# A change to a kernel

A Trainium2 kernel in Tile. Each change is traced through the code before it is run; then its result is given, and at the end why.

## The inputs

From the reference program:

~~~python
D_MODEL = 1024
BATCH = 1
SEQ = 256
DEPTH = 2
D_FF = 2816
EPS = 1e-6
Q_BLOCK = 128
NEG_INF = -1e30
MLA_HEADS = 8
MLA_NOPE_DIM = 64
MLA_ROPE_DIM = 32
MLA_V_DIM = 64
MLA_Q_RANK = 256
MLA_KV_RANK = 128
ROPE_BASE = 10000.0
DIFF_HEADS = 8
DIFF_HEAD_DIM = 32
POOL_WINDOWS = (2, 4, 8, 16)
POOL_GROUP = 128
POOL_WIDTH = POOL_GROUP * len(POOL_WINDOWS)
N_BRANCH = 3
BRANCH_WIDTH = 512
DIFF_QK = DIFF_HEADS * 2 * DIFF_HEAD_DIM
DIFF_V = DIFF_HEADS * 2 * DIFF_HEAD_DIM
GATE_WIDTH = N_BRANCH * D_MODEL
IN_SPLITS = (MLA_Q_RANK, MLA_KV_RANK, MLA_ROPE_DIM, DIFF_QK, DIFF_QK, DIFF_V, POOL_WIDTH, GATE_WIDTH)
IN_WIDTH = sum(IN_SPLITS)
HEAD_DIM = 64
D_PLE = 256
ATTN_Q_HEADS = 8
ATTN_KV_HEADS = 2
ATTN_GROUP = ATTN_Q_HEADS // ATTN_KV_HEADS
WINDOW = 128
ROPE_THETA = 500000.0
ROPE_DIM = HEAD_DIM // 4
MLSTM_HEADS = 4
MLSTM_CHUNK = 64
MLSTM_CONV = 4
GATE_CAP = 15.0
RWKV_HEADS = 4
RWKV_W_RANK = 64
RWKV_A_RANK = 64
RWKV_G_RANK = 128
RWKV_GN_EPS = 64e-5
def setup_inputs(seed=0):
    out = dict(first_inputs(seed))
    for name, value in second_inputs(seed + 1).items():
        if name != "x":
            out[name + "_2"] = value
    return out
def setup_inputs(seed=0):
    import zlib
    import numpy as np
    out = dict(_drawn_inputs(seed))
    spreads = {}
    factors = {'ffn1_norm': 2.886,
     'mla_q_norm': 8.0,
     'mla_kv_norm': 7.595,
     'diff_subln': 3.265,
     'pool_b': 3.71,
     'ffn2_norm': 3.968,
     'attn_sinks_2': 4.088,
     'mlstm_i_bias_2': 64.0,
     'rwkv_k_k_2': 34.408,
     'rwkv_ln_b_2': 8.0,
     'ln_ffn2_post_2': 3.016,
     'ln_ple_pre_2': 4.111}
    for name, (base, spread) in spreads.items():
        noise = np.random.default_rng([zlib.crc32(name.encode()), seed]).standard_normal(out[name].shape)
        drawn = base * np.exp(spread * noise) if base else spread * noise
        out[name] = __import__('jax').numpy.asarray(drawn.astype(out[name].dtype))
    for name, factor in factors.items():
        out[name] = (out[name] * factor).astype(out[name].dtype)
    return out
~~~

## The kernel

This version passes the check below. Parts that the changes do not touch are left out, as marked.

~~~python
import math
from contextlib import ExitStack, contextmanager
import numpy as np
import concourse.bass as bass
from concourse import mybir
F32 = mybir.dt.float32
F32R = mybir.dt.float32r
I32 = mybir.dt.int32
BF16 = mybir.dt.bfloat16
BF16_NP = mybir.dt.np(BF16)
AF = mybir.ActivationFunctionType
ALU = mybir.AluOpType
AX = mybir.AxisListType
PSUM = bass.MemoryType.PSUM
P = 128
T = 256
D = 1024
DFF = 2816
DEPTH = 2
CH = 2048
# ... lines 21 to 23 left out
EPS = 1e-6
# ... lines 25 to 58 left out
def layout(inp):
# ... lines 60 to 90 left out
    pair = [h for i in range(4) for h in (i, i + 4)]
    wq = w[:, :, :512].reshape(DEPTH, D, 8, 64)[:, :, pair].reshape(DEPTH, D, 512)
# ... lines 93 to 146 left out
    up = (p[None, :] > p[:, None]).astype(np.float32)
# ... lines 148 to 163 left out
    for q in range(P):
        if q % 64 < 8:
            rot[q + 8, q] = -1.0
        elif q % 64 < 16:
# ... lines 168 to 170 left out
    c["icnt"] = np.broadcast_to(np.concatenate([1.0 / np.minimum(t + 1, wd) for wd in (2, 4, 8, 16)]), (P, 64))
# ... lines 172 to 176 left out
    d["cst"] = np.ascontiguousarray(
        np.concatenate([np.asarray(c[n], np.float32) for n, _ in _const_names()], axis=1))
    d["msk"] = np.ascontiguousarray(
        np.concatenate([np.asarray(m[n]) for n, _ in _mask_names()], axis=1).astype(BF16_NP))
    return d
def two(b):
    return b.rearrange("p (a t) -> p a t", a=2)
def four(b):
    return b.rearrange("p (a t) -> p a t", a=4)
def bc(x, n):
    return x.unsqueeze(1).to_broadcast([x.shape[0], n, x.shape[1]])
class Net:
    def __init__(s, tc, ctx, A):
        s.tc, s.nc, s.A, s.n, s.tags = tc, tc.nc, A, 0, {}
# ... lines 191 to 198 stand in the diff
        s.moff, nm = _offsets(_mask_names())
        s.x = s.tile([P, 8, T], "x")
# ... lines 201 to 208 stand in the diff
        s.mhalf = s.tile([P, 16], "mhalf")
        nc.vector.memset(s.mhalf, -0.5)
    @contextmanager
    def phase(s, name, sb, ps):
        s.n += 1
        with s.tc.tile_pool(name=f"{name}_{s.n}", bufs=1, reuse_waits="tile") as a, \
                s.tc.tile_pool(name=f"{name}p_{s.n}", bufs=1, space=PSUM, reuse_waits="tile") as b:
            old = s.tags
            s.tags = {**old, **{t: (a, n) for t, n in sb.items()}, **{t: (b, n) for t, n in ps.items()}}
            yield
            s.tags = old
    def tile(s, shape, tag, dt=F32):
        s.n += 1
        pool, bufs = s.tags[tag]
        return pool.tile(shape, dt, tag=tag, name=f"{tag}_{s.n}", bufs=bufs)
    def t2(s, tag, dt=F32):
        return s.tile([P, 2, T], tag, dt)
    def ps(s, tag):
        return s.tile([P, 512], tag)
    def v(s, name, k=0, n=1):
        o, w = s.voff[name]
        return s.vec[:, o + k:o + k + n]
    def c(s, name, lo=0, hi=None):
        o, w = s.coff[name]
        return s.cst[:, o + lo:o + (w if hi is None else hi)]
# ... lines 234 to 263 stand in the diff
        for k in range(8):
# ... lines 265 to 280 stand in the diff
        s.nc.vector.tensor_scalar(v, ss, 1.0 / dim, eps, op0=ALU.mult, op1=ALU.add)
        s.nc.gpsimd.tensor_tensor(r, v, s.mhalf[:, :n], op=ALU.pow)
        return r, v
    def colsum(s, sq):
        b = s.ps("st")
        for h in range(2):
# ... lines 287 to 300 stand in the diff
        if gain is None:
            nc.scalar.activation(hi, src, AF.Copy)
            nc.vector.tensor_tensor(lo, src, hi.bitcast(F32), op=ALU.subtract)
# ... lines 304 to 309 stand in the diff
    def quad(w, i):
        if i not in w.ts:
            w.ts[i] = w.s.tile([P, min(4, w.n - 4 * i), T], w.tag, w.dt)
# ... lines 313 to 315 left out
    def pair(w, b):
        return w.quad(b // 2)[:, (b % 2) * 2:(b % 2) * 2 + 2]
class Act:
    def __init__(a, s, n, tag="act"):
        a.hi, a.lo = Wide(s, n, tag, F32R), Wide(s, n, tag, F32R)
    def __getitem__(a, k):
        return a.hi[k], a.lo[k]
class Norm:
    def __init__(n, s, gain):
        n.s, n.gain = s, gain
        n.act = Act(s, 8)
        n.acc = None
    def tile(n, k):
        if n.gain:
            n.s.split(*n.act[k], n.s.x[:, k], n.s.v(n.gain, k))
    def squares(n, b):
        s = n.s
        nc = s.nc
        sq = s.t2("sq")
        nc.scalar.activation(sq, s.x[:, 2 * b:2 * b + 2], AF.Square)
        if n.acc is not None:
            nc.vector.tensor_tensor(sq, n.acc, sq, op=ALU.add)
        n.acc = sq
    def step(n, b):
        n.tile(2 * b)
        n.tile(2 * b + 1)
        n.squares(b)
    def finish(n):
        s = n.s
        t = s.tile([P, T], "csum")
# ... lines 346 to 405 stand in the diff
        nc.vector.tensor_tensor(ga, two(g), bc(rb, 2), op=ALU.mult)
        nc.scalar.activation(ga, ga, AF.Silu)
        if j:
            u, = s.gemm([wu[j]], act, ("up",))
        nc.vector.tensor_tensor(ga, two(u), ga, op=ALU.mult)
        h = (s.t2("hh", F32R), s.t2("hl", F32R))
        s.split(h[0], h[1], ga)
        if prev is not None:
# ... lines 414 to 432 stand in the diff
    pi_ = s.tile([P, T], "row", I32)
    nc.scalar.dma_start(out=pi_, in_=pos_ap.to_broadcast([P, T]))
    ang, k, r = s.tile([P, T], "row"), s.tile([P, T], "row"), s.tile([P, T], "row")
# ... lines 436 to 441 left out
    c2 = float(np.float32(round((2 * math.pi - c1) * 2.0 ** 21) / 2.0 ** 21))
    c3 = float(np.float32(2 * math.pi - c1 - c2))
# ... lines 444 to 448 left out
    sin, cos = s.tile([P, T], "cs"), s.tile([P, T], "cs")
# ... lines 450 to 454 left out
def distances(s, pos_ap):
    nc = s.nc
    pk, pq = s.tile([P, T], "row", I32), s.tile([P, 2], "posq", I32)
    nc.scalar.dma_start(out=pk, in_=pos_ap.to_broadcast([P, T]))
    nc.scalar.dma_start(out=pq, in_=pos_ap.rearrange("o (h p) -> (o p) h", p=P))
    hk, lk = s.tile([P, T], "row"), s.tile([P, T], "row")
    hq, lq = s.tile([P, 2], "v2"), s.tile([P, 2], "r2")
    for src, hi, lo in ((pk, hk, lk), (pq, hq, lq)):
        sh = s.tile([P, T], "row", I32)[:, :src.shape[1]]
# ... lines 464 to 468 left out
    for h, o in ((1, slice(0, 256)), (0, slice(256, 384))):
        ks = slice(0, 256) if h else slice(0, 128)
        t = s.tile([P, T], "row")[:, ks]
# ... lines 472 to 476 left out
SMX = dict(mx=3, sm=3, rs=3)
# ... lines 478 to 485 left out
def transposed(s, blocks):
    nc = s.nc
    b = s.ps("PT")
    for i, a in enumerate(blocks):
        nc.tensor.transpose(b[:, i * P:(i + 1) * P], a, s.c("ident"))
    t = s.tile([P, len(blocks) * P], "pT")
    nc.scalar.activation(t, b[:, :len(blocks) * P], AF.Copy)
    return t
def mix_a(s, nrm, l, nxt):
    with s.phase("ma", dict(th=6, y=4, qk=4, cc=4, sc=3, pT=2, qm=2, lam=3, o8=2, **SMX),
                 dict(S=2, PT=2, O=1)):
        _mix_a(s, nrm, l, nxt)
# ... lines 498 to 510 stand in the diff
    cqa = (s.t2("pT", F32R), s.t2("pT", F32R))
    for k in range(2):
        s.split(cqa[0][:, k], cqa[1][:, k], cq[:, k], s.v(f"a_qn_{l}", k))
    cka = (s.tile([P, T], "row", F32R), s.tile([P, T], "row", F32R))
    s.split(cka[0], cka[1], ckv, s.v(f"a_kvn_{l}"))
    sq = s.t2("sc")
    nc.scalar.activation(sq, cq, AF.Square)
    sq1 = s.tile([P, T], "row")
    nc.vector.tensor_tensor(sq1, sq[:, 0], sq[:, 1], op=ALU.add)
    rq, _ = s.rstd(s.colsum(sq1), 2, 256)
    sq2 = s.tile([P, T], "row")
    nc.scalar.activation(sq2, ckv, AF.Square)
    rk, _ = s.rstd(s.colsum(sq2), 2, P)
    rqb, rkb = s.spread(rq, 96 ** -0.5), s.spread(rk)
    pin = s.tile([P, 4, T], "th")
    for j in range(2):
        b, = s.gemm([A["a_win"][l, 6 + j]], act)
        nc.vector.tensor_tensor(pin[:, 2 * j:2 * j + 2], two(b), r2, op=ALU.mult)
    wq, = s.weights([A["a_wuq"][l]], 2 * 768)
    qT, kT = Wide(s, 8, "qk"), Wide(s, 8, "qk")
    cos, sin = s.cs1
    for c in range(3):
        b = s.ps("S")
# ... lines 534 to 540 stand in the diff
                    nc.vector.tensor_tensor(qT[4 * c + 2 * j + e][:64], b[e * 64:e * 64 + 64, j * T:(j + 1) * T],
                                            rqb[e * 64:e * 64 + 64], op=ALU.mult)
        else:
            qr = s.t2("sc")
            nc.vector.tensor_tensor(qr, two(b), bc(rqb, 2), op=ALU.mult)
            br = s.ps("PT")
            nc.tensor.matmul(br, lhsT=s.c("rot"), rhs=qr.rearrange("p a t -> p (a t)"), start=True, stop=True)
            qs = s.t2("sc")
            nc.vector.tensor_tensor(qs, two(br), bc(sin, 2), op=ALU.mult)
            nc.vector.tensor_tensor(qr, qr, bc(cos, 2), op=ALU.mult)
            for h in range(8):
                e = slice(32 * (h % 4), 32 * (h % 4) + 32)
# ... lines 553 to 555 left out
    ks = s.tile([32, T], "row")
    nc.vector.tensor_tensor(ks, bkr[:32, :T], sin[:32], op=ALU.mult)
    nc.vector.tensor_tensor(kr, kr, cos[:32], op=ALU.mult)
# ... lines 559 to 570 stand in the diff
                                        rkb[e * 64:e * 64 + 64], op=ALU.mult)
# ... lines 572 to 578 stand in the diff
    aa = [s.tile([P, 4, T], "th"), s.tile([P, 4, T], "th")]
    pq = Act(s, 4, "th")
    cur = pin
    for st in range(4):
        sh = 1 << st
        dst = aa[st % 2]
        nc.vector.tensor_tensor(dst[:, st:, sh:], cur[:, st:, sh:], cur[:, st:, :T - sh], op=ALU.add)
        nc.vector.tensor_copy(dst[:, st:, :sh], cur[:, st:, :sh])
        m = s.tile([P, T], "row")
        nc.vector.scalar_tensor_tensor(m[:, 16:], dst[:, st, 16:], 0.5 / sh, pin[:, st, 16:], op0=ALU.mult, op1=ALU.subtract)
        nc.vector.tensor_tensor(m[:, :16], dst[:, st, :16], s.c("icnt", 16 * st, 16 * st + 16), op=ALU.mult)
        nc.vector.tensor_tensor(m[:, :16], m[:, :16], pin[:, st, :16], op=ALU.subtract)
        s.split(*pq[st], m)
        cur = dst
    for c in range(2):
# ... lines 594 to 600 stand in the diff
            nc.vector.tensor_scalar(y, b[:, j * T:(j + 1) * T], s.v(f"a_pb_{l}", g), s.v(f"a_ps_{l}", g),
                                    op0=ALU.add, op1=ALU.mult)
            s.split(*yp[g], y)
    dqk = Wide(s, 8, "cc")
    vd = []
    def proj(j):
        if j < 4:
            b, = s.gemm([A["a_win"][l, j]], act)
            nc.vector.scalar_tensor_tensor(dqk.pair(j), two(b), 32 ** -0.5 if j < 2 else 1.0, r2, op0=ALU.mult, op1=ALU.mult)
        else:
            if not vd:
                vd.append(s.tile([P, 2, 512], "cc"))
            b = s.gemm_t(A["a_win"][l, j], act)
            for h in range(2):
                nc.scalar.activation(vd[0][:, h, (j - 4) * T:(j - 3) * T], b[:, h * T:(h + 1) * T], AF.Copy,
                                     scale=nrm.r[:, h:h + 1])
    th = Wide(s, 24, "th")
    def gate(i):
        b, = s.gemm([A["a_win"][l, 8 + i]], act)
        g = th.pair(i)
        nc.vector.tensor_tensor(g, two(b), r2, op=ALU.mult)
        nc.scalar.activation(g, g, AF.Tanh, scale=0.5)
    def mla(qt):
        nk = P * (qt + 1)
        ob = s.ps("O")
        for pr in range(4):
# ... lines 627 to 636 left out
            pt = transposed(s, [sc[:, e, j * P:(j + 1) * P] for e in range(2) for j in range(qt + 1)])
# ... lines 638 to 650 left out
    lb = s.ps("st")
    nc.tensor.matmul(lb[:, :2], lhsT=s.c("ones")[:32], rhs=lp[:32], start=True, stop=True)
# ... lines 653 to 656 left out
    def diff(qt):
# ... lines 658 to 660 left out
        for j in range(4):
# ... lines 662 to 664 left out
            for e in range(2):
# ... lines 666 to 676 left out
                pt = transposed(s, [sc[:, 0, i * P:(i + 1) * P] for i in range(qt + 1)])
# ... lines 678 to 680 left out
                if hd == 7:
# ... lines 682 to 686 left out
                    r, _ = s.rstd(ss, 8, 64, tv="o8", tr="o8")
# ... lines 688 to 690 left out
                    for i in range(4):
                        nc.tensor.transpose(tb[:, i * P:(i + 1) * P], of[:, i * P:(i + 1) * P], s.c("ident"))
                    ts = slice(qt * P, (qt + 1) * P)
                    s.split(yd.hi.quad(0)[:, :, ts], yd.lo.quad(0)[:, :, ts], four(tb), nlam[:, 1:2])
# ... lines 695 to 704 left out
    for i in range(12):
        gate(i)
        for _ in range(2 if i % 2 == 0 else 1):
            next(it, None)
    for _ in it:
# ... lines 710 to 712 left out
    for n, y in ((2, yp), (0, ym), (1, yd)):
        for hf in range(2):
            w, = s.weights([A["a_wbr"][l, hf * 3 + n]])
# ... lines 716 to 722 stand in the diff
                if n == 2:
                    nc.vector.scalar_tensor_tensor(m, g, 1.0, two(bs[i]), op0=ALU.add, op1=ALU.mult)
                else:
                    t = s.t2("sc")
                    nc.vector.scalar_tensor_tensor(t, g, 1.0, two(bs[i]), op0=ALU.add, op1=ALU.mult)
                    nc.vector.tensor_tensor(m, m, t, op=ALU.add)
                if n == 1:
                    s.split(ma.hi.pair(2 * hf + i), ma.lo.pair(2 * hf + i), m, 0.5)
    def add(b, ps):
        xs = s.x[:, 2 * b:2 * b + 2]
        nc.vector.tensor_tensor(xs, xs, two(ps), op=ALU.add)
        nxt.step(b)
    b0, b1 = s.gemm([A["a_wout"][l, 0], A["a_wout"][l, 1]], ma)
    add(0, b0)
    add(1, b1)
    for j in (2, 3):
# ... lines 739 to 745 stand in the diff
    def shift(j, b):
        u, d = s.t2("ud"), s.t2("ud")
        nc.vector.tensor_tensor(u, two(b), r2, op=ALU.mult)
# ... lines 749 to 751 left out
            nc.vector.scalar_tensor_tensor(U[2 * j + i], d[:, i], s.v(f"b_mu_{l}", 2 * j + i), u[:, i], op0=ALU.mult, op1=ALU.add)
    half, omk, gam = s.tile([P, 4], "half"), s.tile([P, 2], "omk"), s.tile([P, 2, 4], "gam")
# ... lines 754 to 760 stand in the diff
    tw, sg = s.tile([P, T], "row"), s.tile([P, T], "sg")
    nc.scalar.activation(tw[:64], U[6][:64], AF.Tanh)
    nc.scalar.activation(tw[64:], U[6][64:], AF.Copy)
    nc.scalar.activation(sg, U[7], AF.Tanh, scale=0.5)
    nc.vector.tensor_scalar(sg, sg, 1.0, None, op0=ALU.add)
    yield
    bw, ba = s.ps("rw"), s.ps("rw")
# ... lines 768 to 770 left out
    lw, a = s.t2("el"), s.t2("el")
    for j in range(2):
        nc.scalar.activation(lw[:, j], bw[:, j * T:(j + 1) * T], AF.Tanh, bias=half[:, j:j + 1], scale=0.5)
        nc.scalar.activation(a[:, j], ba[:, j * T:(j + 1) * T], AF.Tanh, bias=half[:, 2 + j:3 + j], scale=0.5)
# ... lines 775 to 782 left out
    Ei, Ep = s.t2("el"), s.t2("el")
    nc.scalar.activation(Ei, L, AF.Exp, scale=-1.0)
    ep4, l4, e4 = (x.rearrange("p a (c t) -> p a c t", c=4) for x in (Ep, L, E))
    nc.vector.memset(ep4[:, :, :, 0:1], 1.0)
    for j in range(2):
        nc.scalar.activation(ep4[:, j, :, 1:], l4[:, j, :, :63], AF.Exp)
# ... lines 789 to 795 stand in the diff
        kc = s.v(f"b_kk_{l}", j)
        nc.scalar.activation(sq[:, j], U[2 + j], AF.Square, scale=kc)
        nc.vector.tensor_scalar(kk[:, j], U[2 + j], kc, None, op0=ALU.mult)
    bs = s.ps("st")
    for h in range(2):
        for j in range(2):
            nc.tensor.matmul(bs[:, (2 * h + j) * 2:(2 * h + j) * 2 + 2], lhsT=sq[:, j, h * P:(h + 1) * P], rhs=s.c("m2"),
                             start=True, stop=True)
    v8, rn = s.tile([P, 8], "t8"), s.tile([P, 8], "t8")
    nc.vector.tensor_scalar(v8, bs[:, :8], 1e-24, None, op0=ALU.max)
    nc.gpsimd.tensor_tensor(rn, v8, s.mhalf[:, :8], op=ALU.pow)
    yield
    bn = s.ps("rw")
    rx = s.tile([P, 8, 64], "ud")
    nc.vector.tensor_copy(rx, rn.unsqueeze(2).to_broadcast([P, 8, 64]))
    rxf = rx.rearrange("p a d -> p (a d)")
    for j in range(2):
        for h in range(2):
            q = (2 * h + j) * 2
            nc.tensor.matmul(bn[:, j * T + h * P:j * T + (h + 1) * P],
                             lhsT=rxf[:, q * 64:(q + 2) * 64], rhs=s.c("ident"), start=True, stop=True)
    k2 = s.t2("el")
# ... lines 818 to 820 left out
    nc.vector.tensor_tensor(kk, kk, two(bn), op=ALU.mult)
# ... lines 822 to 824 left out
    nc.vector.tensor_tensor(kk, kk, a, op=ALU.mult)
# ... lines 826 to 837 left out
    bb = s.ps("rw")
# ... lines 839 to 842 left out
    bg = s.ps("rw")
# ... lines 844 to 848 left out
        b = s.ps("rw")
        for h in range(2):
            for j in range(2):
                nc.tensor.transpose(b[:, (2 * h + j) * P:(2 * h + j + 1) * P], f(j, h), s.c("ident"))
# ... lines 853 to 857 left out
    for h in range(2):
        for j in range(2):
            for e in range(2):
                u = 4 * h + 2 * j + e
                b = s.ps("rw")
# ... lines 863 to 865 left out
                if u % 2 == 0:
                    un.append(s.tile([P, 2, 512], "ra"))
# ... lines 868 to 879 left out
        nc.vector.tensor_tensor(X[:, o], X[:, o], nb4(s.c("ident")), op=ALU.add)
        b = s.ps("rw")
        for i in range(4):
            nc.tensor.transpose(b[:, i * P:(i + 1) * P], X[:, 4 * h + i], s.c("ident"))
# ... lines 884 to 887 left out
    for st in range(5):
        for h in range(2):
            o = slice(4 * h, 4 * h + 4)
            b = s.ps("rw")
# ... lines 892 to 899 left out
                b = s.ps("rw")
# ... lines 901 to 904 left out
            b = s.ps("rw")
# ... lines 906 to 911 left out
    b = s.ps("rw")
# ... lines 913 to 917 left out
    b = s.ps("rw")
# ... lines 919 to 924 left out
    ub, yb = s.ps("rw"), s.ps("rw")
# ... lines 926 to 944 left out
            sb = s.ps("st")
# ... lines 946 to 969 left out
    yc, sq = s.tile([P, 8, 64], "el"), s.tile([P, 8, 64], "el")
    nc.vector.tensor_tensor(yc, y8, b8(mu), op=ALU.subtract)
    nc.scalar.activation(sq, yc, AF.Square)
    nc.vector.tensor_reduce(ss, sq, axis=AX.X, op=ALU.add)
    rg, _ = s.rstd(ss, 8, 64, 64e-5, "t8", "t8")
# ... lines 975 to 977 left out
    b = s.ps("rw")
    for h in range(2):
        for j in range(2):
            nc.tensor.transpose(b[:, (2 * j + h) * P:(2 * j + h + 1) * P], ycf[:, (2 * h + j) * P:(2 * h + j + 1) * P], s.c("ident"))
# ... lines 982 to 988 left out
def mlstm(s, nrm, l, rb, yh, yl):
    nc, A = s.nc, s.A
    act, r2 = nrm.act, bc(rb, 2)
    b, = s.gemm([A["b_win_if"][l]], act, width=64)
    gi, gf, one = (s.tile([4, T], "row") for _ in range(3))
# ... lines 994 to 1000 left out
    nc.scalar.activation(gf, gf, AF.Exp, scale=-15.0)
    nc.scalar.activation(gf, gf, AF.Ln, bias=1.0)
    nc.vector.memset(one, 1.0)
    G, M = s.tile([4, T], "row"), s.tile([4, T], "row")
# ... lines 1005 to 1013 left out
            nc.tensor.transpose(bt[:, (2 * i + h) * 4:(2 * i + h) * 4 + 4], x[:4, h * P:(h + 1) * P], s.c("ident")[:4, :4])
# ... lines 1015 to 1021 left out
        nc.vector.tensor_tensor(x, two(b), r2, op=ALU.mult)
# ... lines 1023 to 1030 left out
        nc.scalar.activation(t, o, AF.Tanh, scale=0.5)
# ... lines 1032 to 1039 left out
    for h in range(2):
        nc.scalar.activation(va[:, h, :, 0:64], b[:, h * T:(h + 1) * T].rearrange("p (a d) -> p a d", a=4), AF.Copy,
                             scale=nrm.r[:, h:h + 1])
# ... lines 1043 to 1045 left out
    nc.vector.tensor_tensor(so, two(bo), r2, op=ALU.mult)
    nc.scalar.activation(so, so, AF.Tanh, scale=0.5)
# ... lines 1048 to 1053 left out
        nc.tensor.matmul(bm[:, :T], lhsT=s.c("ident")[:4, hd:hd + 1].to_broadcast([4, P]), rhs=M[:4], start=True, stop=True)
# ... lines 1055 to 1084 left out
    rr, _ = s.rstd(ss, 8, 64, EPS, "t8", "t8")
    nc.vector.tensor_tensor(rr, rr, de, op=ALU.mult)
    h8 = s.tile([P, 8, 64], "sc")
    nc.vector.tensor_tensor(h8, num, rr.unsqueeze(2).to_broadcast([P, 8, 64]), op=ALU.mult)
# ... lines 1089 to 1093 left out
            nc.tensor.transpose(b[:, (2 * j + h) * P:(2 * j + h + 1) * P], nf[:, (2 * h + j) * P:(2 * h + j + 1) * P], s.c("ident"))
    nc.vector.scalar_tensor_tensor(so, so, 1.0, two(b), op0=ALU.add, op1=ALU.mult)
# ... lines 1096 to 1100 left out
def swa(s, nrm, l, rb, yh, yl):
    nc, A = s.nc, s.A
    act, r2 = nrm.act, bc(rb, 2)
# ... lines 1104 to 1111 left out
        nc.vector.tensor_tensor(x, x, bc(cos, n), op=ALU.mult)
# ... lines 1113 to 1115 left out
    nc.vector.tensor_tensor(kv, two(b), r2, op=ALU.mult)
    bv = s.ps("S")
    for h in range(2):
        nc.tensor.transpose(bv[:, h * P:(h + 1) * P], kv[:, 1, h * P:(h + 1) * P], s.c("ident"))
# ... lines 1120 to 1132 left out
    for qt in (1, 0):
        nk = P * (qt + 1)
        ob = s.ps("O")
        for i in range(4):
# ... lines 1137 to 1141 left out
            nc.vector.scalar_tensor_tensor(sc, bc(s.m("sw", 0 if qt else P, 256), 2), NEG, two(b[:, :2 * nk]),
                                           op0=ALU.mult, op1=ALU.add)
            mx, sm, es, rs = (s.tile([P, 2], "t8") for _ in range(4))
# ... lines 1145 to 1156 left out
            pt = transposed(s, [sc[:, e, j * P:(j + 1) * P] for e in range(2) for j in range(qt + 1)])
            for e in range(2):
                for j in range(qt + 1):
                    n = e * (qt + 1) + j
                    nc.tensor.matmul(ob[e * 64:e * 64 + 64, i * P:(i + 1) * P], lhsT=vt[:, j, e * 64:e * 64 + 64],
                                     rhs=pt[:, n * P:(n + 1) * P], start=j == 0, stop=j == qt, skip_group_check=True)
            if i == 3:
                ts = slice(qt * P, (qt + 1) * P)
                s.split(yh[:, :, ts], yl[:, :, ts], four(ob))
            yield
# ... lines 1167 to 1175 stand in the diff
            sw = swa(s, nrm, l, rb, y.hi.quad(0), y.lo.quad(0))
            def items():
                yield from ml
# ... lines 1179 to 1214 stand in the diff
        if done(f"b_ffn1_{l}"):
            return
        n = Norm(s, f"b_f2i_{l}")
        mix_b(s, m, l, n)
# ... lines 1219 to 1228 stand in the diff
                for b in range(4):
                    ps = s.ps("mm")
# ... lines 1231 to 1261 stand in the diff
    with ExitStack() as ctx:
        s = Net(tc, ctx, A)
# ... lines 1264 to 1268 left out
        if stop == "T":
            s.cs2 = rope_table(s, A["pos2"], s.c("invf2"))
            n = Norm(s, "b_mxi_0")
            for b in range(4):
                n.step(b)
            n.finish()
            mix_b(s, n, 0, Norm(s, "b_f2i_0"))
# ... lines 1276 to 1288 stand in the diff
                if done(f"a_ffn1_{l}"):
                    return
# ... lines 1291 to 1295 left out
                ffn_a(s, n, l, 2, m)
# ... lines 1297 to 1299 left out
        rb = s.spread(m.r)
        n = Norm(s, "b_f1i_0")
        for b in range(4):
            for k in (2 * b, 2 * b + 1):
                nc.vector.scalar_tensor_tensor(s.x[:, k], s.x[:, k], s.v("a_fin", k), rb, op0=ALU.mult, op1=ALU.mult)
            n.step(b)
        n.finish()
        if done("a_fin"):
            return
        block_b(s, n, out if stop is None else None, done)
def kernel(**inputs):
# ... lines 1311 to 1315 left out
    A = {n: nc.dram_tensor(n, v.shape, mybir.dt.from_np(v.dtype), kind="ExternalInput").ap() for n, v in arrays.items()}
# ... lines 1317 to 1322 left out
~~~

## The check

Each version is built for the chip and then run in the instruction-level simulator with its race detector on. The run must end, and the outputs must be finite and agree with the reference within bounds. A version can fail by a data race, a semaphore race, a deadlock, NaN or inf, wrong values, a read of memory that it has not written, or a refusal by the build. The simulator fills memory that was never written with NaN and refuses most reads of bytes that still belong to an earlier tile. Tile gives a tile its slot at its first write; tiles of one tag take their slots in the order in which the code first writes them, while other ready work may be reordered; a deadlock over slots is found when the kernel is built.

## Change 1, to the kernel above

~~~diff
--- before.py
+++ after.py
@@ -191,8 +191,8 @@
         nc = s.nc
         ctx.enter_context(s.phase(
             "net",
-            dict(x=1, vec=1, cst=1, msk=1, mhalf=1, cs=2, raw=2, wh=4, wl=4, act=8, sq=2, rb=3, dg=1,
-                 csum=1, pt=3, row=6, v2=4, r2=4, ev=2),
+            dict(x=1, vec=1, cst=1, msk=1, mhalf=1, cs=2, raw=4, wh=8, wl=8, act=8, sq=3, rb=3,
+                 csum=2, row=6, v2=4, r2=4),
             dict(mm=2, st=1)))
         s.voff, nv = _offsets(_vec_names())
         s.coff, ncst = _offsets(_const_names())
@@ -201,8 +201,8 @@
         s.vec = s.tile([P, nv], "vec")
         s.cst = s.tile([P, ncst], "cst")
         s.msk = s.tile([P, nm], "msk", BF16)
+        nc.sync.dma_start(out=s.vec, in_=A["vec"])
         nc.scalar.dma_start(out=s.x[:, 0:2], in_=A["xT"][:, 0:2])
-        nc.scalar.dma_start(out=s.vec, in_=A["vec"])
         nc.scalar.dma_start(out=s.x[:, 2:8], in_=A["xT"][:, 2:8])
         nc.scalar.dma_start(out=s.cst, in_=A["cst"])
         nc.scalar.dma_start(out=s.msk, in_=A["msk"])
@@ -234,30 +234,33 @@
     def m(s, name, lo=0, hi=None):
         o, w = s.moff[name]
         return s.msk[:, o + lo:o + (w if hi is None else hi)]
-    def load(s, ap, n=CH):
-        raw = s.tile([P, CH], "raw")
-        s.nc.sync.dma_start(out=raw[:, :n], in_=ap)
-        return raw
-    def weights(s, aps, n=CH, parts=2):
-        nc = s.nc
-        raws = [s.load(ap, n) for ap in aps]
-        m = n // parts
-        out = [[] for _ in aps]
+    def weights(s, aps, n=CH, parts=4):
+        np_ = -(-n // 1024)
+        m, mp = n // np_, n // parts
+        raws = []
+        for i in range(np_):
+            for ap in aps:
+                raws.append(s.tile([P, 1024], "raw"))
+                s.nc.sync.dma_start(out=raws[-1][:, :m], in_=ap[:, i * m:(i + 1) * m])
+        out = [Weight(mp) for _ in aps]
         for i in range(parts):
-            for raw, o in zip(raws, out):
-                hi, lo = s.tile([P, CH // 2], "wh", F32R), s.tile([P, CH // 2], "wl", F32R)
-                s.split(hi[:, :m], lo[:, :m], raw[:, i * m:(i + 1) * m])
-                o.append((hi, lo))
+            p, o = divmod(i * mp, m)
+            for w, raw in zip(out, raws[p * len(aps):]):
+                hi, lo = s.tile([P, 512], "wh", F32R), s.tile([P, 512], "wl", F32R)
+                s.split(hi[:, :mp], lo[:, :mp], raw[:, o:o + mp])
+                w.parts.append((hi, lo))
         return out
-    def mm3(s, out, w, wsl, a, start, stop):
+    def mm3(s, out, w, c, n, a, start, stop):
+        w = w.cols(c, n)
         for i, (x, y) in enumerate(((0, 0), (0, 1), (1, 0))):
-            s.nc.tensor.matmul(out, lhsT=w[x][:, wsl], rhs=a[y], start=start and i == 0,
+            s.nc.tensor.matmul(out, lhsT=w[x], rhs=a[y], start=start and i == 0,
                                stop=stop and i == 2, skip_group_check=True)
-    def mm3t(s, out, w, wsl, a, h, start, stop):
+    def mm3t(s, out, w, c, n, a, h, start, stop):
+        w = w.cols(c, n)
         for i, (x, y) in enumerate(((0, 0), (1, 0), (0, 1))):
-            s.nc.tensor.matmul(out, lhsT=a[y][:, h * P:h * P + P], rhs=w[x][:, wsl], start=start and i == 0,
+            s.nc.tensor.matmul(out, lhsT=a[y][:, h * P:h * P + P], rhs=w[x], start=start and i == 0,
                                stop=stop and i == 2, skip_group_check=True)
-    def gemm(s, aps, act, tags=("mm", "mm"), width=256):
+    def gemm(s, aps, act, tags=("mm", "mm", "mm"), width=256):
         ws = s.weights(aps, 8 * width)
         bs = [s.ps(t) for _, t in zip(aps, tags)]
         nj = -(-width // P)
@@ -265,16 +268,14 @@
             for w, b in zip(ws, bs):
                 for j in range(nj):
                     m = min(P, width - j * P)
-                    o = (k % 4) * width + j * P
-                    s.mm3(b[:m, j * T:(j + 1) * T], w[k // 4], slice(o, o + m), act[k], k == 0 and j == 0, k == 7)
+                    s.mm3(b[:m, j * T:(j + 1) * T], w, k * width + j * P, m, act[k], k == 0 and j == 0, k == 7)
         return bs
     def gemm_t(s, ap, act, tag="mm"):
         w, = s.weights([ap])
         b = s.ps(tag)
         for k in range(8):
             for h in range(2):
-                s.mm3t(b[:, h * T:(h + 1) * T], w[k // 4], slice((k % 4) * T, (k % 4) * T + T), act[k], h,
-                       k == 0 and h == 0, k == 7)
+                s.mm3t(b[:, h * T:(h + 1) * T], w, k * T, T, act[k], h, k == 0 and h == 0, k == 7)
         return b
     def rstd(s, ss, n, dim, eps=EPS, tv="v2", tr="r2"):
         v, r = s.tile([P, n], tv), s.tile([P, n], tr)
@@ -287,14 +288,15 @@
             s.nc.tensor.matmul(b[:, h:h + 1], lhsT=sq[:, h * P:(h + 1) * P], rhs=s.c("ones", 0, 1),
                                start=True, stop=True)
         return b[:, 0:2]
+    def spread_ps(s, r):
+        b = s.ps("st")
+        for h in range(2):
+            s.nc.tensor.matmul(b[:, h * P:(h + 1) * P], lhsT=r[:, h:h + 1].to_broadcast([P, P]), rhs=s.c("ident"),
+                               start=True, stop=True)
+        return b[:, :T]
     def spread(s, r, scale=1.0, tag="rb"):
-        nc = s.nc
-        dg = s.tile([P, 2, P], "dg")
-        nc.vector.tensor_tensor(dg, bc(s.c("ident"), 2), r.unsqueeze(2).to_broadcast([P, 2, P]), op=ALU.mult)
-        b = s.ps("st")
-        nc.tensor.matmul(b[:, :T], lhsT=s.c("ones"), rhs=dg.rearrange("p a t -> p (a t)"), start=True, stop=True)
         o = s.tile([P, T], tag)
-        nc.scalar.activation(o, b[:, :T], AF.Copy, scale=scale)
+        s.nc.scalar.activation(o, s.spread_ps(r), AF.Copy, scale=scale)
         return o
     def split(s, hi, lo, src, gain=None):
         nc = s.nc
@@ -304,6 +306,13 @@
         else:
             nc.scalar.activation(hi, src, AF.Copy if isinstance(gain, float) else AF.Identity, scale=gain)
             nc.vector.scalar_tensor_tensor(lo, src, gain, hi.bitcast(F32), op0=ALU.mult, op1=ALU.subtract)
+class Weight:
+    def __init__(w, m):
+        w.m, w.parts = m, []
+    def cols(w, c, n):
+        i, o = divmod(c, w.m)
+        assert o + n <= w.m
+        return [t[:, o:o + n] for t in w.parts[i]]
 class Wide:
     def __init__(w, s, n, tag, dt=F32):
         w.s, w.n, w.tag, w.dt, w.ts = s, n, tag, dt, {}
@@ -346,60 +355,90 @@
         s.nc.vector.tensor_tensor(t, n.acc[:, 0], n.acc[:, 1], op=ALU.add)
         n.r, n.var = s.rstd(s.colsum(t), 2, D)
 class Post:
-    def __init__(p, s):
-        p.s, p.banks, p.sum = s, [None] * 4, None
-    def step(p, b, ps):
+    ORDER = (6, 0, 1, 2, 3, 4, 5, 7)
+    def __init__(p, s, gain):
+        p.s, p.gain, p.yg, p.sq, p.sum, p.n = s, gain, [None] * 4, {}, None, 0
+    def total(p, sq, stop=False):
         s = p.s
-        p.banks[b] = two(ps)
-        sq = s.t2("sq")
-        s.nc.scalar.activation(sq, p.banks[b], AF.Square)
         if p.sum is None:
             p.sum = s.ps("st")
-        for i in range(2):
-            for h in range(2):
-                s.nc.tensor.matmul(p.sum[:, h:h + 1], lhsT=sq[:, i, h * P:(h + 1) * P], rhs=s.c("ones", 0, 1),
-                                   start=b == 0 and i == 0 and h == 0, stop=b == 3 and i == 1, skip_group_check=True)
-    def finish(p, eps, gain, half, nxt, out=None):
+        for h in range(2):
+            s.nc.tensor.matmul(p.sum[:, h:h + 1], lhsT=sq[:, h * P:(h + 1) * P], rhs=s.c("ones", 0, 1),
+                               start=p.n == 0 and h == 0, stop=stop, skip_group_check=True)
+        p.n += 1
+    def step(p, o, bank):
         s = p.s
         nc = s.nc
+        if o in (6, 7):
+            p.sq[o] = s.tile([P, T], "csum")
+            nc.scalar.activation(p.sq[o], bank[:, o % 2], AF.Square)
+        elif o % 2:
+            p.sq[o // 2] = s.t2("sq")
+            nc.scalar.activation(p.sq[o // 2], bank, AF.Square)
+        if p.yg[o // 2] is None:
+            p.yg[o // 2] = s.t2("yg")
+        nc.scalar.activation(p.yg[o // 2][:, o % 2], bank[:, o % 2], AF.Copy, scale=s.v(p.gain, o))
+        if o == 3:
+            a = p.sq[0]
+            nc.vector.tensor_tensor(a, a, p.sq[1], op=ALU.add)
+            nc.vector.tensor_tensor(a[:, 0], a[:, 0], a[:, 1], op=ALU.add)
+            p.early = 6 in p.sq
+            if p.early:
+                nc.vector.tensor_tensor(a[:, 0], a[:, 0], p.sq[6], op=ALU.add)
+        if o == 5:
+            a = p.sq[2]
+            nc.vector.tensor_tensor(a[:, 0], a[:, 0], a[:, 1], op=ALU.add)
+    def finish(p, eps, half, nxt, out=None):
+        s = p.s
+        nc = s.nc
+        p.total(p.sq[0][:, 0])
+        p.total(p.sq[2][:, 0])
+        if not p.early:
+            p.total(p.sq[6])
+        p.total(p.sq[7], True)
         v, r = s.tile([P, 2], "v2"), s.tile([P, 2], "r2")
-        if isinstance(eps, float):
-            nc.vector.tensor_scalar(v, p.sum[:, 0:2], 1.0 / D, eps, op0=ALU.mult, op1=ALU.add)
-        else:
-            nc.vector.scalar_tensor_tensor(v, p.sum[:, 0:2], 1.0 / D, eps, op0=ALU.mult, op1=ALU.add)
+        nc.vector.tensor_scalar(v, p.sum[:, 0:2], 1.0 / (D * half * half), eps / (half * half), op0=ALU.mult, op1=ALU.add)
         nc.gpsimd.tensor_tensor(r, v, s.mhalf[:, :2], op=ALU.pow)
-        rb = s.spread(r, half)
-        for k in range(8):
-            t = s.tile([P, T], "pt")
-            nc.vector.scalar_tensor_tensor(t, p.banks[k // 2][:, k % 2], s.v(gain, k), rb, op0=ALU.mult, op1=ALU.mult)
-            nc.vector.tensor_tensor(s.x[:, k], s.x[:, k], t, op=ALU.add)
+        rb = s.spread_ps(r)
+        for b in range(4):
+            for i in ((slice(0, 1), slice(1, 2)) if b == 0 else (slice(0, 2),)):
+                n = i.stop - i.start
+                y, xs = p.yg[b][:, i], s.x[:, 2 * b + i.start:2 * b + i.stop]
+                nc.vector.tensor_tensor(y, y, bc(rb, n), op=ALU.mult)
+                nc.vector.tensor_tensor(xs, xs, y, op=ALU.add)
+                for k in range(i.start, i.stop):
+                    if nxt is not None:
+                        nxt.tile(2 * b + k)
             if nxt is not None:
-                nxt.tile(k)
-            if k % 2:
-                if nxt is not None:
-                    nxt.squares(k // 2)
-                if out is not None:
-                    nc.sync.dma_start(out=out[:, k - 1:k + 1], in_=s.x[:, k - 1:k + 1])
+                nxt.squares(b)
+            if out is not None:
+                nc.sync.dma_start(out=out[:, 2 * b:2 * b + 2], in_=s.x[:, 2 * b:2 * b + 2])
         if nxt is not None:
             nxt.finish()
-def ffn(s, nrm, wg, wu, wd, evac):
+def ffn(s, nrm, wg, wu, wd, evac, pre=None):
     nc = s.nc
-    rb = s.spread(nrm.r)
     act = nrm.act
     acc, prev = [], None
+    rb = None
     def down(j, h, last):
         w, = s.weights([wd[j]])
         if not acc:
             acc.extend(s.ps("acc") for _ in range(4))
-        order = [(kk, o) for o in range(8) for kk in range(2)] if last else [(kk, o) for kk in range(2) for o in range(8)]
+        order = [(kk, o) for o in Post.ORDER for kk in range(2)] if last else [(kk, o) for kk in range(2) for o in range(8)]
         for kk, o in order:
-            s.mm3(acc[o // 2][:, (o % 2) * T:(o % 2 + 1) * T], w[kk], slice(o * P, o * P + P),
+            s.mm3(acc[o // 2][:, (o % 2) * T:(o % 2 + 1) * T], w, kk * D + o * P, P,
                   (h[0][:, kk], h[1][:, kk]), j == 0 and kk == 0 and o % 2 == 0, last and kk == 1)
-            if last and kk == 1 and o % 2 == 1:
-                evac(o // 2, acc[o // 2])
+            if last and kk == 1:
+                evac(o, two(acc[o // 2]))
+    g2 = None
     for j in range(NG):
         if j == 0:
-            g, u = s.gemm([wg[j], wu[j]], act, ("mm", "up"))
+            g, u, g2 = s.gemm([wg[j], wu[j], wg[1]], act, ("mm", "up", "mm"))
+            if pre:
+                pre()
+            rb = s.spread(nrm.r)
+        elif j == 1:
+            g = g2
         else:
             g, = s.gemm([wg[j]], act)
         ga = s.t2("ga")
@@ -414,19 +453,23 @@
             down(j - 1, prev, False)
         prev = h
     down(NG - 1, prev, True)
-FFN_SB = dict(ga=3, hh=3, hl=3, t=2)
+FFN_SB = dict(ga=3, hh=3, hl=3, raw=6, wh=9, wl=9)
 FFN_PS = dict(acc=4, up=1)
-def ffn_a(s, nrm, l, f, nxt):
+def ffn_a(s, nrm, l, f, nxt, pre=None):
     nc, A = s.nc, s.A
-    with s.phase("fa", FFN_SB, FFN_PS):
-        rh = s.spread(nrm.r, 0.5)
-        def evac(b, ps):
+    with s.phase("fa", dict(t=2, **FFN_SB), FFN_PS):
+        rh = []
+        def evac(o, bank):
+            if o % 2 == 0:
+                return
+            if not rh:
+                rh.append(s.spread(nrm.r, 0.5))
             t = s.t2("t")
-            nc.vector.tensor_tensor(t, two(ps), bc(rh, 2), op=ALU.mult)
-            xs = s.x[:, 2 * b:2 * b + 2]
+            nc.vector.tensor_tensor(t, bank, bc(rh[0], 2), op=ALU.mult)
+            xs = s.x[:, o - 1:o + 1]
             nc.vector.tensor_tensor(xs, xs, t, op=ALU.add)
-            nxt.step(b)
-        ffn(s, nrm, A[f"a_wgate{f}"][l], A[f"a_wup{f}"][l], A[f"a_wdown{f}"][l], evac)
+            nxt.step(o // 2)
+        ffn(s, nrm, A[f"a_wgate{f}"][l], A[f"a_wup{f}"][l], A[f"a_wdown{f}"][l], evac, pre)
         nxt.finish()
 def rope_table(s, pos_ap, invf):
     nc = s.nc
@@ -498,13 +541,13 @@
 def _mix_a(s, nrm, l, nxt):
     nc, A = s.nc, s.A
     lam0 = 0.8 - 0.6 * math.exp(-0.3 * l)
+    act = nrm.act
+    bq, = s.gemm([A["a_win_q"][l]], act)
+    bk, = s.gemm([A["a_win_kv"][l]], act, width=160)
     rb = s.spread(nrm.r)
     r2 = bc(rb, 2)
-    act = nrm.act
-    bq, = s.gemm([A["a_win_q"][l]], act)
     cq = s.t2("sc")
     nc.vector.tensor_tensor(cq, two(bq), r2, op=ALU.mult)
-    bk, = s.gemm([A["a_win_kv"][l]], act, width=160)
     ckv, kr = s.tile([P, T], "row"), s.tile([32, T], "row")
     nc.vector.tensor_tensor(ckv, bk[:, :T], rb, op=ALU.mult)
     nc.vector.tensor_tensor(kr, bk[:32, T:], rb[:32], op=ALU.mult)
@@ -534,7 +577,7 @@
         for k in range(2):
             for j in range(2):
                 o = (2 * c + j) * P
-                s.mm3(b[:, j * T:(j + 1) * T], wq[k], slice(o, o + P), (cqa[0][:, k], cqa[1][:, k]), k == 0 and j == 0, k == 1)
+                s.mm3(b[:, j * T:(j + 1) * T], wq, k * 768 + o, P, (cqa[0][:, k], cqa[1][:, k]), k == 0 and j == 0, k == 1)
         if c < 2:
             for j in range(2):
                 for e in range(2):
@@ -559,12 +602,12 @@
     nc.vector.tensor_tensor(kr, kr, ks, op=ALU.add)
     for t in (kT.quad(0), kT.quad(1)):
         nc.vector.tensor_copy(t[64:96], bc(kr, 4))
-    wkv, = s.weights([A["a_wukv"][l]], 1024)
+    wkv, = s.weights([A["a_wukv"][l]], 1024, 2)
     for c in range(2):
         b = s.ps("S")
         for j in range(2):
             o = (2 * c + j) * P
-            s.mm3(b[:, j * T:(j + 1) * T], wkv[0], slice(o, o + P), cka, j == 0, True)
+            s.mm3(b[:, j * T:(j + 1) * T], wkv, o, P, cka, j == 0, True)
         for j in range(2):
             for e in range(2):
                 nc.vector.tensor_tensor(kT[4 * c + 2 * j + e][:64], b[e * 64:e * 64 + 64, j * T:(j + 1) * T],
@@ -572,7 +615,7 @@
     vm, vd = s.tile([P, 2, 512], "cc"), None
     for h in range(2):
         b = s.ps("S")
-        s.mm3t(b, wkv[1], slice(0, 512), cka, h, True, True)
+        s.mm3t(b, wkv, 512, 512, cka, h, True, True)
         nc.scalar.activation(vm[:, h], b, AF.Copy, scale=rk[:, h:h + 1])
     ym, yd, yp = Act(s, 4, "y"), Act(s, 4, "qk"), Act(s, 4, "y")
     wp, = s.weights([A["a_wpool"][l]], 512, 1)
@@ -594,7 +637,7 @@
         b = s.ps("S")
         for j in range(2):
             g = 2 * c + j
-            s.mm3(b[:, j * T:(j + 1) * T], wp[0], slice(g * P, g * P + P), pq[g], j == 0, True)
+            s.mm3(b[:, j * T:(j + 1) * T], wp, g * P, P, pq[g], j == 0, True)
         for j in range(2):
             g = 2 * c + j
             y = s.tile([P, T], "row")
@@ -716,7 +759,7 @@
             bs = [s.ps("S" if hf else "mm"), s.ps("S" if hf else "mm")]
             for k in range(4):
                 for o in range(4):
-                    s.mm3(bs[o // 2][:, (o % 2) * T:(o % 2 + 1) * T], w[k // 2], slice((k % 2) * 512 + o * P, (k % 2) * 512 + o * P + P),
+                    s.mm3(bs[o // 2][:, (o % 2) * T:(o % 2 + 1) * T], w, k * 512 + o * P, P,
                           y[k], k == 0 and o % 2 == 0, k == 3)
             for i in range(2):
                 g, m = th.pair(4 * n + 2 * hf + i), mg.pair(2 * hf + i)
@@ -739,7 +782,7 @@
         b, = s.gemm([A["a_wout"][l, j]], ma, ("S",))
         add(j, b)
     nxt.finish()
-def rwkv(s, nrm, l, rb, yh, yl):
+def rwkv(s, nrm, l, rb, first, yh, yl):
     nc, A = s.nc, s.A
     act, r2 = nrm.act, bc(rb, 2)
     U = Wide(s, 8, "ra")
@@ -754,7 +797,7 @@
     nc.vector.tensor_scalar(half[:, 0:2], s.v(f"b_w0_{l}", 0, 2), 0.5, None, op0=ALU.mult)
     nc.vector.tensor_scalar(half[:, 2:4], s.v(f"b_a0_{l}", 0, 2), 0.5, None, op0=ALU.mult)
     nc.vector.tensor_scalar(omk, s.v(f"b_ka_{l}", 0, 2), -1.0, 1.0, op0=ALU.mult, op1=ALU.add)
-    b3, b1 = s.gemm([A["b_win_r"][l, 3], A["b_win_r"][l, 1]], act)
+    b3, b1, b0 = first
     shift(3, b3)
     wrk = s.tile([P, 768], "ra")
     nc.sync.dma_start(out=wrk, in_=A["b_wrk"][l])
@@ -789,7 +832,7 @@
     nc.vector.tensor_copy(gam.unsqueeze(3), e4[:, :, :, 63:64])
     yield
     shift(1, b1)
-    b0, b2 = s.gemm([A["b_win_r"][l, 0], A["b_win_r"][l, 2]], act)
+    b2, = s.gemm([A["b_win_r"][l, 2]], act)
     k3 = U.pair(1)
     sq, kk = s.t2("el"), s.t2("el")
     for j in range(2):
@@ -1167,9 +1210,10 @@
 def mix_b(s, nrm, l, nxt):
     nc, A = s.nc, s.A
     with s.phase("mb", dict(ra=7, rp=4, el=6, ud=2, sg=1, half=1, omk=1, gam=1, S_=2, bdf=1, t8=12), dict(rw=2)):
+        first = s.gemm([A["b_win_r"][l, 3], A["b_win_r"][l, 1], A["b_win_r"][l, 0]], nrm.act, ("mm", "mm", "rw"))
         rb = s.spread(nrm.r)
         y = Act(s, 8)
-        rw = rwkv(s, nrm, l, rb, y.hi.pair(3), y.lo.pair(3))
+        rw = rwkv(s, nrm, l, rb, first, y.hi.pair(3), y.lo.pair(3))
         next(rw)
         with s.phase("mb1", dict(att=2, va=1, cm=1, so=1, nu=1, sink=1, km=1, vt=1, sc=3, pT=1), dict(S=1, PT=1, O=1)):
             ml = mlstm(s, nrm, l, rb, y.hi.pair(2), y.lo.pair(2))
@@ -1179,36 +1223,36 @@
                 yield from sw
             for _ in items():
                 next(rw, None)
-        with s.phase("mb2", {}, dict(accB=2)):
+        with s.phase("mb2", dict(yg=4), dict(accB=2)):
             acc = [s.ps(t) for t in ("mm", "mm", "accB", "accB")]
-            post = Post(s)
+            post = Post(s, f"b_mxo_{l}")
             for j in range(4):
                 last = j == 3
                 if last:
                     for _ in rw:
                         pass
                 w, = s.weights([A["b_wout"][l, j]])
-                order = [(kk, o) for o in range(8) for kk in range(2)] if last else [(kk, o) for kk in range(2) for o in range(8)]
+                order = [(kk, o) for o in Post.ORDER for kk in range(2)] if last else [(kk, o) for kk in range(2) for o in range(8)]
                 for kk, o in order:
-                    s.mm3(acc[o // 2][:, (o % 2) * T:(o % 2 + 1) * T], w[kk], slice(o * P, o * P + P),
+                    s.mm3(acc[o // 2][:, (o % 2) * T:(o % 2 + 1) * T], w, kk * D + o * P, P,
                           y[2 * j + kk], j == 0 and kk == 0 and o % 2 == 0, last and kk == 1)
-                    if last and kk == 1 and o % 2 == 1:
-                        post.step(o // 2, acc[o // 2])
+                    if last and kk == 1:
+                        post.step(o, two(acc[o // 2]))
                 next(rw, None)
                 next(rw, None)
-            post.finish(EPS, f"b_mxo_{l}", 1.0, nxt)
+            post.finish(EPS, 1.0, nxt)
 def ffn_b(s, nrm, l, f, nxt, fill=None):
     A = s.A
-    post = Post(s)
+    post = Post(s, f"b_f{f}o_{l}")
     ffn(s, nrm, A[f"b_wgate{f}"][l], A[f"b_wup{f}"][l], A[f"b_wdown{f}"][l], post.step)
     if fill:
         fill()
-    post.finish(EPS, f"b_f{f}o_{l}", 0.5, nxt)
+    post.finish(EPS, 0.5, nxt)
 def block_b(s, n, out, done):
     nc, A = s.nc, s.A
     for l in range(DEPTH):
         m = Norm(s, f"b_mxi_{l}")
-        with s.phase("fb", FFN_SB, FFN_PS):
+        with s.phase("fb", dict(yg=4, **FFN_SB), FFN_PS):
             ffn_b(s, n, l, 1, m)
         if l == 0:
             s.cs2 = rope_table(s, A["pos2"], s.c("invf2"))
@@ -1219,10 +1263,10 @@
         if done(f"b_mix_{l}"):
             return
         m = Norm(s, f"b_pli_{l}")
-        with s.phase("pl", dict(pj=2, pe=3, pg=2), {}):
+        with s.phase("pl", dict(pj=2), {}):
             pj = Wide(s, 8, "pj")
             def proj():
-                pt, pa = s.t2("pe"), (s.t2("pe", F32R), s.t2("pe", F32R))
+                pt, pa = s.t2("ga"), (s.t2("hh", F32R), s.t2("hl", F32R))
                 nc.sync.dma_start(out=pt, in_=A["pT"][l])
                 s.split(pa[0], pa[1], pt)
                 w, = s.weights([A["b_wpp"][l]])
@@ -1231,31 +1275,31 @@
                     for k in range(2):
                         for j in range(2):
                             o = (2 * b + j) * P
-                            s.mm3(ps[:, j * T:(j + 1) * T], w[k], slice(o, o + P), (pa[0][:, k], pa[1][:, k]), k == 0 and j == 0, k == 1)
+                            s.mm3(ps[:, j * T:(j + 1) * T], w, k * D + o, P, (pa[0][:, k], pa[1][:, k]), k == 0 and j == 0, k == 1)
                     nc.scalar.activation(pj.pair(b), two(ps), AF.Copy)
-            with s.phase("fb", FFN_SB, FFN_PS):
+            with s.phase("fb", {**FFN_SB, "yg": 4, "wh": 8, "wl": 8}, FFN_PS):
                 ffn_b(s, n, l, 2, m, proj)
             if done(f"b_ffn2_{l}"):
                 return
-            with s.phase("pg", {}, dict(pgb=4)):
-                rb = s.spread(m.r)
-                post = Post(s)
+            with s.phase("pg", dict(yg=4, pg=2), dict(pgb=4)):
+                post = Post(s, f"b_plo_{l}")
                 def gate(b, ps):
                     g = s.t2("pg")
                     nc.vector.tensor_tensor(g, two(ps), bc(rb, 2), op=ALU.mult)
                     nc.scalar.activation(g, g, AF.Tanh, scale=0.5)
                     o = pj.pair(b)
                     nc.vector.scalar_tensor_tensor(o, g, 1.0, o, op0=ALU.add, op1=ALU.mult)
-                    post.step(b, o.rearrange("p a t -> p (a t)"))
-                b0, b1 = s.gemm([A["b_wpg"][l, 0], A["b_wpg"][l, 1]], m.act)
-                gate(0, b0)
-                gate(1, b1)
-                for j in (2, 3):
-                    b, = s.gemm([A["b_wpg"][l, j]], m.act, ("pgb",))
-                    gate(j, b)
+                    for i in range(2):
+                        post.step(2 * b + i, o)
+                bs = s.gemm([A["b_wpg"][l, j] for j in range(3)], m.act, ("mm", "mm", "pgb"))
+                rb = s.spread(m.r)
+                for j in range(3):
+                    gate(j, bs[j])
+                b, = s.gemm([A["b_wpg"][l, 3]], m.act, ("pgb",))
+                gate(3, b)
                 last = l + 1 == DEPTH
                 n = None if last else Norm(s, f"b_f1i_{l + 1}")
-                post.finish(4 * EPS, f"b_plo_{l}", 1.0, n, out if last else None)
+                post.finish(4 * EPS, 1.0, n, out if last else None)
         if done(f"b_ple_{l}"):
             return
 def program(tc, A, out, stop=None):
@@ -1276,13 +1320,16 @@
             nc.sync.dma_start(out=out, in_=s.x)
             return
         n = Norm(s, "a_ffn1_0")
-        for b in range(4):
-            n.step(b)
-        n.finish()
+        for k in range(8):
+            n.tile(k)
+        def pre():
+            for b in range(4):
+                n.squares(b)
+            n.finish()
         with s.phase("A", dict(dist=1, posq=1), {}):
             for l in range(DEPTH):
                 m = Norm(s, f"a_mix_{l}")
-                ffn_a(s, n, l, 1, m)
+                ffn_a(s, n, l, 1, m, pre if l == 0 else None)
                 if l == 0:
                     s.cs1 = rope_table(s, A["pos1"], s.c("invf1"))
                     s.dist = distances(s, A["pos1"])
~~~

### Trace

**Step 1. Hunks in order.**
- Net tags: raw 2 x 8 KiB to 4 x 4 KiB, wh/wl 4 x 4 KiB to 8 x 2 KiB each, sq 2 to 3, csum 1 to 2; `dg`, `pt`, `ev` go.
- `vec` is loaded on the sync queue first.
- `weights`, `Weight.cols`, `mm3`, `mm3t`, `gemm`, `gemm_t`: weights in pieces of 1024 columns and parts of n/4; up to three operands.
- `spread_ps`: two matmuls into `st`, no diagonal.
- `Post`: evacuates to `yg`, squares in sq/csum, sums in `st` only in `finish`.
- `ffn`: three-way first gemm, `pre`, `Post.ORDER`. `ffn_a`: late `rh`. FFN_SB has its own raw=6, wh=9, wl=9.
- `_mix_a`: gemms before `spread`, new column indices.
- `rwkv`/`mix_b`: `first` puts b3, b1, b0 in mm, mm, rw; `yg` in mb2.
- `block_b`: `proj` on ga/hh/hl; pg phase with yg=4, pg=2.
- `program`: squares of the first norm deferred into `pre`.

**Step 2. Does every column slice stay inside one part and name the right bytes?**
- n=2048: np_=2, m=1024, mp=512. Part 2: `divmod(1024, 1024)` = (1, 0), so `raws[len(aps):]`, the second piece of each operand, since raws are appended piece-major.
- Gemm k=5, j=1: column 1408 is part 2, offset 384, length 128; it ends at 512.
- n=1280 (width 160): m=640, mp=320. k=1, j=1: column 288, length 32, ends at 320.
- n=1536: mp=384, three blocks of 128.
- wkv with parts 2: mp=512, and `cols(512, 512)` is exactly part 1.
- wp: one part of 512. width 64: mp=128, two k per part.
- The assertion `o + n <= w.m` holds in all of these, and each part's first m columns are written by `split` before a matmul reads them.

**Step 3. Can the three-operand gemm stall over slots?** Two pieces of three operands make 6 raws and 12 wh/wl tiles. In mix_b and pg, raw has 4 slots and wh 8.
- raw 4 waits for raw 0, which is done after parts 0 and 1 of operand 0; those need wh tiles 0 and 3, both free.
- wh order is part-major: tiles 0-2 part 0, 3-5 part 1, 6-7 part 2 of operands 0 and 1. Tile 8 waits for tile 0, whose readers are the k=0 and k=1 matmuls of operand 0. These need only part 0, `act` and a PSUM bank.
- Tile 9 waits for tile 1, and so on. The last, tile 11, waits for tile 3, read at k=2,3.

No matmul that frees a slot needs a later tile. Releases lie later in the code, but those instructions become ready and may be placed first. In ffn, raw=6 and wh=9 (8 under pl) are looser or equal. The suspicion closes.

**Step 4. Does b0 in tag rw block `bw, ba = s.ps("rw"), s.ps("rw")`?** rw has two banks. b0 takes one, bw the other, and ba must wait.
- bw is read by `nc.scalar.activation(lw[:, j], bw...)`, which does not need ba; after both j it is free.
- b0's evacuation comes after `b2, = s.gemm(...)`, whose bank is mm: b3's slot is freed by `shift(3, b3)`, b1's by `shift(1, b1)`. Neither reads ba in the printed lines.

Lines 768-770 and 775-782 are left out. Even if bw and ba matmuls alternate there, bw's second half is independent of ba's first. Thus ba has a way to a bank by bw, and no printed edge makes a cycle.

**Step 5. PSUM banks and ffn order.** ffn: mm 2, st 1, acc 4, up 1 = 8. The first gemm uses mm, up, mm; at j=1 `g = g2`, and u takes `up` after u0's multiply. pg: 2+1+4 = 7. mb2: 2+1+2+2 = 7; mb1: 2+1+2+3 = 8.

Accumulation starts stay at j=0, kk=0, o even, in the unchanged non-last order. In the last pass o=6 comes first with no start flag, so no bit is cleared. Post reads half 6 before the matmuls of o=7 write the other half of that bank; the language serializes same-bank accesses of two engines, and the Trainium skill's PSUM page permits a synchronised read amid an accumulation group.

**Step 6. Post by hand.** ORDER 6,0,1,2,3,4,5,7:
- o=6: csum tile, `sq[6]`, `yg[3]` half 0.
- o=1: `sq[0]` = squares of 0,1. o=3: `sq[1]`; sq[0] gains it, its halves fold, and since 6 is present it gains sq[6]; `early` is True.
- o=5: `sq[2]` folds. o=7: `sq[7]`.

`finish` adds sq[0], sq[2], sq[7]: all eight blocks once. In pg the order is natural, so `early` is False and sq[6] gets its own matmul; again eight.

Slots: sq needs 2 and has 3, csum needs 2. The next norm's squares take slots after these reads.

The first `total` has start at h=0 only; that clears the whole bank's bits, so the h=1 column overwrites and later ones add, as the PSUM page states. `p.n` rises, so start is not repeated.

Scale: v = sum/(D·h²) + eps/h², and v^-0.5 = h·rstd. With h=0.5 and h=1 this equals the old `half` factor. 4·EPS in pg is kept.

**Step 7. Is `spread_ps` right and legal?** out[m,n] = Σk r[k,h]·ident[k,n] = r[n,h]: the same row on all partitions. The second start clears bits, not data, and the halves are disjoint columns. A step-0 stationary operand already occurs at `s.c("ident")[:4, hd:hd+1].to_broadcast([4, P])`, in fp32.

`y * bc(rb, n)` has one PSUM input, which the VectorE rule allows. `st` has one bank: p.sum is last read by the `v` instruction, before `spread_ps` first writes; rb is last read before `nxt.finish`'s colsum writes. No cycle: nothing in the loop takes `st`.

**Step 8. Who writes the moved reads?** `pre` runs `n.finish()` before `s.spread(nrm.r)`; `n.tile(k)` for all k ran earlier. `pre` closes over `n`, but is called in the first ffn_a, before the name can be rebound. `rh` is made at o=1; nrm.r has stayed live, and r2 has 4 slots. `vec` on another queue is a tracked write. `proj` runs inside the fb phase, so ga/hh/hl exist; pj belongs to pl.

**Step 9. SBUF.** Net in KiB: x 8, act 32, raw 16, wh 16, wl 16, sq 6, rb 3, csum 2, row 6, cs 2 = 107, plus vec, cst, msk and small tiles. The largest FFN phase is under pl: ga/hh/hl 18, raw 24, wh 16, wl 16, yg 8, pj 8 = 90. That makes 197 KiB against about 208 usable. The widths of vec, cst and msk are in left-out lines, so the total cannot be formed exactly; the named constants are a few 128-column blocks, bf16 masks and short vectors, which would fit in the remaining 11 KiB. fa: 107 + 82 + distances (about 1.5) = 190.5.

**Step 10. Weighing.** No wrong index, missing writer or cycle was found. The riskiest new access is ba's bank behind b0 and bw; it is closed by `nc.scalar.activation(lw[:, j], bw[:, j * T:(j + 1) * T], ...)`, which frees bw on its own. The unseen constant widths leave a build refusal for space as the next possibility, and slot stalls after that. The forecast is that the version passes.

Verdict before the run: it passes the check (chance of passing: 77 in 100).

### Result

The version passed the check.

## Why change 1 passed

A near version deadlocked:

~~~text
DeadlockException: Deadlock detected!
Tile raw_3214_18406 (needed by I-18409, InstDMACopy from kernel.py::242) is waiting for a slot of tag 'raw' of pool 'net_1' (bufs=2); all of that tag's slots are held by raw_3212_18404, raw_3213_18405.
If the tiles on a line above must be live at the same time, raise bufs= for their tag or give some of them another tag.
  line 1363, in kernel: with tile.TileContext(nc) as tc:
~~~

From that version to this one (the hunks that bear on the fault; 3 others are left out):

~~~diff
--- before.py
+++ after.py
@@ -192,5 +192,5 @@
         ctx.enter_context(s.phase(
             "net",
-            dict(x=1, vec=1, cst=1, msk=1, mhalf=1, cs=2, raw=2, wh=8, wl=8, act=8, sq=3, rb=3,
+            dict(x=1, vec=1, cst=1, msk=1, mhalf=1, cs=2, raw=4, wh=8, wl=8, act=8, sq=3, rb=3,
                  csum=2, row=6, v2=4, r2=4),
             dict(mm=2, st=1)))
@@ -235,17 +235,19 @@
         o, w = s.moff[name]
         return s.msk[:, o + lo:o + (w if hi is None else hi)]
-    def weights(s, aps, n=CH, parts=4, loads=1):
-        raws = [s.tile([P, CH], "raw") for _ in aps]
-        m = n // loads
-        for i in range(loads):
-            for raw, ap in zip(raws, aps):
-                s.nc.sync.dma_start(out=raw[:, i * m:(i + 1) * m], in_=ap[:, i * m:(i + 1) * m])
-        m = n // parts
-        out = [Weight(m) for _ in aps]
+    def weights(s, aps, n=CH, parts=4):
+        np_ = -(-n // 1024)
+        m, mp = n // np_, n // parts
+        raws = []
+        for i in range(np_):
+            for ap in aps:
+                raws.append(s.tile([P, 1024], "raw"))
+                s.nc.sync.dma_start(out=raws[-1][:, :m], in_=ap[:, i * m:(i + 1) * m])
+        out = [Weight(mp) for _ in aps]
         for i in range(parts):
-            for raw, o in zip(raws, out):
+            p, o = divmod(i * mp, m)
+            for w, raw in zip(out, raws[p * len(aps):]):
                 hi, lo = s.tile([P, 512], "wh", F32R), s.tile([P, 512], "wl", F32R)
-                s.split(hi[:, :m], lo[:, :m], raw[:, i * m:(i + 1) * m])
-                o.parts.append((hi, lo))
+                s.split(hi[:, :mp], lo[:, :mp], raw[:, o:o + mp])
+                w.parts.append((hi, lo))
         return out
     def mm3(s, out, w, c, n, a, start, stop):
~~~

The change introduces gemms with three weight operands: in `ffn`, in `mix_b` (`first = s.gemm(...)`) and in the pg phase. The weakest place is `raw` in `net_1`, used outside the FFN phases.

The deciding rule is the check's stated one: tiles of one tag are first written in code order.

In the near version `raw=2`, and each operand filled one whole `raw` tile. The third operand's load needed the first one's slot. That slot is free only after all four parts of operand 0 are split. Its part 1 is `wh` tile 3, which must follow tile 2, operand 2's part 0, and that reads the missing raw. The message shows the slot wait, not the `wh` order behind it: `raw_3214_18406` waits, with both slots held by `raw_3212_18404` and `raw_3213_18405`. It does not name the gemm; `net_1` points to `mix_b` or pg if the near version's FFN phases have their own `raw`, as they do here.

Here `raw=4` holds the first pieces of all three operands and one second piece. `raws.append(s.tile([P, 1024], "raw"))` halves each tile, so four take the 16 KiB that two took. Raw 4 waits only for raw 0's parts 0 and 1 (`wh` tiles 0 and 3), and raws 1 and 2 are already loaded, so tile 3 can be written. The kernel before the change was protected because its gemms named at most two operands against `raw=2`. No run is shown of pieces of 1024 with `raw=2`.

On a chip. No chip run of this version is shown, and a pass in the simulator leaves that open.

The trace in hindsight. The forecast was right. Step 3 decided it: "raw 4 waits for raw 0", then `wh` tiles 0 and 3, then tile 8 on tile 0; these counts recompute. It leaves unstated that tile 3 also needs raws 1 and 2 resident, which `raw=4` gives. Step 10 calls the `ba` bank the riskiest access; the near run shows the raw slots were the tighter place. Step 4 rested on left-out lines around `bw`/`ba`, and step 9 guessed that the unseen constants fit in 11 KiB; the pass settles both for the build.

To carry over. When a gemm gains a weight operand, check that the raw tag can hold every operand's first piece at once, because part-major splits make operand 0's later parts wait for the last operand's first load.
